# A change to a kernel

A Trainium2 kernel in raw Bass. Each change is traced through the code before it is run; then its result is given, and at the end why.

## The inputs

From the reference program:

~~~python
D_MODEL = 1024
BATCH = 1
SEQ = 256
DEPTH = 2
DEC_BATCH = 1
DEC_SEQ = 32
PAST_LEN = 512
CHUNK = 64
MIX_WIDTH = D_MODEL
C_CONV = MIX_WIDTH // 2
CONV_WIDTH = 31
N_HEADS = 8
HEAD_DIM = (MIX_WIDTH - C_CONV) // N_HEADS
ATT_WIDTH = N_HEADS * HEAD_DIM
N_IDX_HEADS = 8
IDX_DIM = 64
MAX_TOPK = 256
Q_BLOCK = 128
D_FF = 2816
ROPE_THETA = 10000.0
EPS = 1e-6
ATT_SCALE = HEAD_DIM ** -0.5
IDX_SCALE = IDX_DIM ** -0.5
IDX_HEAD_SCALE = N_IDX_HEADS ** -0.5
IN_COLS = 2 * C_CONV + 3 * ATT_WIDTH + N_IDX_HEADS * IDX_DIM + IDX_DIM + N_IDX_HEADS
kernel_name = 'hymba_conformer_dsa_stream_step'
_drawn_inputs = setup_inputs
def setup_inputs(seed: int = 0) -> dict:
    key = jax.random.key(seed)
    ks = jax.random.split(key, 24)
    f32 = jnp.float32
    def nrm(k, shape, scale):
        return jax.random.normal(k, shape, f32) * scale
    def gain(k, shape):
        return 1.0 + 0.02 * jax.random.normal(k, shape, f32)
    return {
        'x_prompt': nrm(ks[0], (BATCH, SEQ, D_MODEL), 1.0),
        'x_sample': nrm(ks[1], (DEC_BATCH, DEC_SEQ, D_MODEL), 1.0),
        'cache_k': nrm(ks[2], (DEPTH, DEC_BATCH, PAST_LEN, N_HEADS, HEAD_DIM), 1.0),
        'cache_v': nrm(ks[3], (DEPTH, DEC_BATCH, PAST_LEN, N_HEADS, HEAD_DIM), 1.0),
        'cache_kidx': nrm(ks[4], (DEPTH, DEC_BATCH, PAST_LEN, IDX_DIM), 1.0),
        'state_conv': nrm(ks[5], (DEPTH, DEC_BATCH, CONV_WIDTH - 1, C_CONV), 0.5),
        'ffn1_norm_pre': gain(ks[6], (DEPTH, D_MODEL)),
        'ffn1_norm_post': gain(ks[7], (DEPTH, D_MODEL)),
        'ffn1_w_up': nrm(ks[8], (DEPTH, D_MODEL, 2 * D_FF), D_MODEL ** -0.5),
        'ffn1_w_down': nrm(ks[9], (DEPTH, D_FF, D_MODEL), D_FF ** -0.5),
        'mix_norm_pre': gain(ks[10], (DEPTH, D_MODEL)),
        'mix_norm_post': gain(ks[11], (DEPTH, D_MODEL)),
        'w_in': nrm(ks[12], (DEPTH, D_MODEL, IN_COLS), D_MODEL ** -0.5),
        'conv_w': nrm(ks[13], (DEPTH, CONV_WIDTH, C_CONV), CONV_WIDTH ** -0.5),
        'conv_b': nrm(ks[14], (DEPTH, C_CONV), 0.02),
        'conv_ln_g': gain(ks[15], (DEPTH, C_CONV)),
        'conv_ln_b': nrm(ks[16], (DEPTH, C_CONV), 0.02),
        'w_out': nrm(ks[17], (DEPTH, MIX_WIDTH, D_MODEL), MIX_WIDTH ** -0.5),
        'ffn2_norm_pre': gain(ks[18], (DEPTH, D_MODEL)),
        'ffn2_norm_post': gain(ks[19], (DEPTH, D_MODEL)),
        'ffn2_w_up': nrm(ks[20], (DEPTH, D_MODEL, 2 * D_FF), D_MODEL ** -0.5),
        'ffn2_w_down': nrm(ks[21], (DEPTH, D_FF, D_MODEL), D_FF ** -0.5),
    }
def setup_inputs(seed=0):
    import zlib
    import numpy as np
    out = dict(_drawn_inputs(seed))
    spreads = {}
    factors = {'ffn2_norm_pre': 3.009, 'ffn2_norm_post': 3.907}
    for name, (base, spread) in spreads.items():
        noise = np.random.default_rng([zlib.crc32(name.encode()), seed]).standard_normal(out[name].shape)
        drawn = base * np.exp(spread * noise) if base else spread * noise
        out[name] = __import__('jax').numpy.asarray(drawn.astype(out[name].dtype))
    for name, factor in factors.items():
        out[name] = (out[name] * factor).astype(out[name].dtype)
    return out
~~~

## The kernel

This version passes the check below. Parts that the changes do not touch are left out, as marked.

~~~python
from contextlib import ExitStack
import numpy as np
import concourse.bass as bass
from concourse import mybir
F32 = mybir.dt.float32
F32R = mybir.dt.float32r
ALU = mybir.AluOpType
ACT = mybir.ActivationFunctionType
P = 128
D = 1024
SEQ = 256
DEC = 32
T = SEQ + DEC
PAST = 512
SKEYS = PAST + DEC
DEPTH = 2
DFF = 2816
KD = D // P
KF = DFF // P
CC = 512
CT = CC // P
TAPS = 31
HIST = TAPS - 1
HEADS = 8
HD = 64
CHUNK = 64
THETA = 10000.0
TOPK_P = min(256, SEQ // 4)
TOPK_S = min(256, SKEYS // 4)
EPS = 1e-6
STRIP = 256
NEG = -1.0e30
BARRED = -1.0e38
# ... lines 34 to 41 stand in the diff
WARM_UP = (512,) * 10
FILL = (512,) * 3
QI_COL = 5 * CC
KI_COL = QI_COL + CC
WIDX = HD + HEADS
EXT = HIST + SEQ + HIST + DEC
CO = EXT - HIST
SAMPLE_AT = SEQ + HIST
U_UP, U_DOWN, U_IN, U_OUT = 4 * UP_STEPS, 24, 24, 8
U_LAYER = 2 * (U_UP + U_DOWN) + U_IN + U_OUT
QUAD = P // 4
TQ = (TAPS + 3) // 4
GROUPS = CC // QUAD
SPAN = CO + 4 * (TQ - 1)
SPAN0 = (0, P, T - P)
KEEP_BUSY = 3
# ... lines 58 to 61 left out
QI, A, G, Q, K, V = 0, 4, 8, 12, 16, 20
# ... lines 63 to 66 left out
def gain(n, l, c):
    return (n * DEPTH + l) * KD + c
def cvec(n, l, ct):
    return 6 * DEPTH * KD + (n * DEPTH + l) * CT + ct
def build(nc, ins, consts, outs):
    (y_prompt, y_sample, prompt_k, prompt_v, prompt_ki, prompt_conv,
     sample_k, sample_v, sample_ki, sample_conv) = outs
    with ExitStack() as ctx:
# ... lines 75 to 77 left out
        at = [0]
        def sb(name, shape, dt=F32):
            size = int(np.prod(shape[1:])) * 4
            t = nc.alloc_sbuf_tensor_at(name, list(shape), dt, offset=BASE + at[0])
            at[0] += (size + 31) // 32 * 32
            assert at[0] <= SIZE - 64, (name, at[0])
            return t
# ... lines 85 to 100 left out
        shared_a = at[0]
        upd = sb("upd", [P, 2 * T])
        tail_at = at[0]
        sil = sb("sil", [P, 2 * T])
        gt = sb("gt", [P, 2 * T])
        g_at = at[0]
        ghi = sb("ghi", [P, KF * T], F32R)
        glo = sb("glo", [P, KF * T], F32R)
        g_end = at[0]
        proj_at = at[0]
        proj = sb("proj", [P, 24 * T])
        ident = sb("ident", [P, P])
# ... lines 113 to 117 left out
        tap4 = sb("tap4", [P, DEPTH * GROUPS * TQ])
# ... lines 119 to 135 left out
        at[0] = g_at
        kTs = sb("kTs", [P, 4, SKEYS])
        rel_at = at[0]
        relS = sb("relS", [P, 2, SKEYS])
        maskS = sb("maskS", [P, SKEYS])
        ropa_at = at[0]
        ropa = sb("ropa", [P, 3, T])
        ropb = sb("ropb", [P, 3, T])
        kc_at = at[0]
        kc = sb("kc", [P, 4, CC])
        at[0] = kc_at
        rep = [sb("rep0", [P, 4, 2, SPAN])]
        kc_end = at[0]
# ... lines 149 to 151 left out
        assert at[0] <= g_end, at[0] - g_end
        at[0] = g_at
        sqx = sb("sqx", [P, KD, T])
        at[0] = rel_at
        prob = sb("prob", [P, 2, SKEYS])
        at[0] = ropa_at
        probP = sb("probP", [P, 4, 384])
        assert at[0] <= kc_at
        at[0] = g_at
        pairT = sb("pairT", [P, 4, 384])
        assert at[0] <= rel_at
        at[0] = proj_at
        krow = sb("krow", [P, 3, CC])
        crow = sb("crow", [HIST, 2, CC])
        assert at[0] <= proj_at + Q * T * 4
        at[0] = proj_at + QI * T * 4
        rep.append(sb("rep1", [P, 4, 2, SPAN]))
        assert at[0] <= proj_at + Q * T * 4
        at[0] = proj_at + Q * T * 4
        kidx = sb("kidx", [P, 4, 2 * HD])
        wtail = sb("wtail", [P, KD, WIDX])
        assert at[0] <= proj_at + K * T * 4
        at[0] = proj_at + K * T * 4
        kiTs = sb("kiTs", [P, SKEYS])
        taprow = sb("taprow", [P, DEPTH, P])
        prow = sb("prow", [120, P])
        assert at[0] <= proj_at + V * T * 4
# ... lines 179 to 184 stand in the diff
        assert at[0] <= g_at
        at[0] = g_at
        xrow = sb("xrow", [P, 3, D])
        fill = sb("fill", [P, 512], F32R)
        gain0 = sb("gain0", [KD, P])
        par0 = sb("par0", [P, KD])
        sqx0 = sb("sqx0", [P, KD, T])
        assert at[0] <= g_end
        ps = ctx.enter_context(nc.psum_tensor("ps", [P, 8 * 512], F32))
        def bank(b, rows=slice(0, P), lo=0, n=T):
            return ps[rows, 512 * b + lo:512 * b + lo + n]
        const_in = sem("const_in")
        ident_in = sem("ident_in")
        taps_in = sem("taps_in")
        taps_T = sem("taps_T")
# ... lines 200 to 212 left out
        x_ready = sem("x_ready")
# ... lines 214 to 229 left out
        y_saved = sem("y_saved")
        acc_ready = sem("acc_ready")
        rcol_ready = sem("rcol_ready")
# ... lines 233 to 299 left out
        xT_done = sem("xT_done")
        xrow_ready = sem("xrow_ready")
        yrow_ready = sem("yrow_ready")
        y_out = sem("y_out")
# ... lines 304 to 312 left out
        def _(sp):
            def load(q, wait, src, n=8):
                sp.wait_ge(lo_ready, wait)
                sp.dma_start(raw[:, q, 0:n, :], src).then_inc(loaded[q], 16)
            def up_step(f, i):
                w = w_of[f % 2][0]
                u = ffn_unit(f)
                load(0, u + 4 * i - 2, strip_view(w, f // 2, 0, D, i * STRIP))
                load(1, u + 4 * i, strip_view(w, f // 2, 0, D, i * STRIP + DFF))
            def down_step(f, i):
                w = w_of[f % 2][1]
                u = ffn_unit(f) + U_UP
                for r in range(6):
                    d, part = divmod(r, 3)
                    load(r % 2, u + 12 * i + 2 * r - 2,
                         strip_view(w, f // 2, part * 8 * P, PARTS[part] * P, (2 * i + d) * STRIP), PARTS[part])
            def in_step(m, i, c0):
                u = mix_unit(m)
                load(0, u + 4 * i - 2, strip_view("w_in", m, 0, D, c0))
                load(1, u + 4 * i, strip_view("w_in", m, 0, D, c0 + STRIP))
            def replicate(b):
                for j in range(4):
                    for g in range(4):
                        sp.dma_start(rep[b][QUAD * j:QUAD * (j + 1), g, :, :],
                                     ext[QUAD * g:QUAD * (g + 1), 2 * b:2 * b + 2, j:j + SPAN]).then_inc(rep_in[b], 16)
            def x_block(b):
                cols = slice(2 * b * P, 2 * (b + 1) * P)
                sp.dma_start(xrow[:, 0:2, cols],
                             ins["x_prompt"][0, :, cols].rearrange("(j p) d -> p j d", p=P)).then_inc(xcol_in[b], 16)
            def first_unit(rel, signal):
                q, half = divmod(rel, 2)
                w = ins["ffn1_w_up"][0].rearrange("(k p) n -> p k n", p=P)
                sp.dma_start(raw[:, q, :, half * P:(half + 1) * P],
                             w[:, :, bass.ds(q * DFF + half * P, P)]).then_inc(signal, 16)
            for f in range(2 * DEPTH):
                if f == 0:
                    x_block(0)
                    sp.dma_start(xrow[0:DEC, 2, :], ins["x_sample"][0]).then_inc(x_in, 16)
# ... lines 351 to 357 left out
                    for n, name in enumerate(("ffn1_norm_pre", "ffn1_norm_post", "mix_norm_pre", "mix_norm_post",
                                              "ffn2_norm_pre", "ffn2_norm_post")):
                        r = gain(n, 0, 0)
                        sp.dma_start(prow[r:r + DEPTH * KD, :],
                                     ins[name].rearrange("l (c p) -> (l c) p", p=P)).then_inc(par_in, 16)
                    for n, name in enumerate(("conv_b", "conv_ln_g", "conv_ln_b")):
                        r = cvec(n, 0, 0)
                        sp.dma_start(prow[r:r + DEPTH * CT, :],
# ... lines 366 to 368 left out
                if f % 2:
                    m = f // 2
                    up_step(f, 1)
                    sp.wait_ge(crow_ready, 2 * m + 2)
                    sp.wait_ge(krow_ready, 3 * m + 3)
                    sp.dma_start(prompt_conv[m, 0], crow[:, 0, :]).then_inc(late_out, 16)
                    sp.dma_start(sample_conv[m, 0], crow[:, 1, :]).then_inc(late_out, 16)
                    sp.dma_start(prompt_k[m, 0].rearrange("(j p) h d -> p j (h d)", p=P), krow[:, 0:2, :]).then_inc(late_out, 16)
                    sp.dma_start(sample_k[m, 0].rearrange("p h d -> p (h d)"), krow[0:DEC, 2, :]).then_inc(late_out, 16)
                with sp.Fori(2 if f % 2 else 1, UP_STEPS) as i:
                    up_step(f, i)
                if f % 2 == 0:
# ... lines 381 to 383 left out
                    sp.wait_ge(lo_ready, ffn_unit(f) + U_UP - 2)
                    sp.dma_start(wtail[:], w_tail).then_inc(tail_in, 16)
                    sp.dma_start(kidx[:, :, 0:HD], kix).then_inc(kidx_in, 16)
                    sp.dma_start(kidx[:, :, HD:2 * HD], kix).then_inc(kidx_in, 16)
                    sp.dma_start(statein[:], ins["state_conv"][m, 0]).then_inc(state_in, 16)
                with sp.Fori(0, 2) as i:
                    down_step(f, i)
                if f % 2 == 0:
                    in_step(m, 0, QI_COL)
                    in_step(m, 1, 0)
                    sp.wait_ge(x_ready, 8 * (3 * m + 1) + 1)
                    sp.dma_start(kc[:], ins["cache_k"][m, 0].rearrange("(j p) h d -> p j (h d)", p=P)).then_inc(kc_in, 16)
                    sp.dma_start(vc[:], ins["cache_v"][m, 0].rearrange("(j p) h d -> p j (h d)", p=P)).then_inc(vc_in, 16)
                    with sp.Fori(2, 5) as i:
                        in_step(m, i, (i - 1) * 2 * STRIP)
                    sp.wait_ge(u_ready, 4 * m + 4)
                    sp.wait_ge(st_ready, m + 1)
                    sp.wait_ge(kcT_done, 4 * m + 4)
                    replicate(0)
                    in_step(m, 5, 4 * 2 * STRIP)
                    replicate(1)
                    u = mix_unit(m) + U_IN
                    for i in range(2):
                        for q in range(2):
                            load(q, u + 4 * i + 2 * q - 2, strip_view("w_out", m, 0, D, (2 * i + q) * STRIP))
                    sp.wait_ge(vrow_ready, 3 * m + 3)
                    sp.wait_ge(kirow_ready, m + 1)
                    sp.dma_start(prompt_v[m, 0].rearrange("(j p) h d -> p j (h d)", p=P), vrow[:, 0:2, :]).then_inc(rows_out, 16)
                    sp.dma_start(sample_v[m, 0].rearrange("p h d -> p (h d)"), vrow[0:DEC, 2, :]).then_inc(rows_out, 16)
                    sp.dma_start(prompt_ki[m, 0].rearrange("(j p) d -> p j d", p=P), kirow[:, 0:2, :]).then_inc(rows_out, 16)
                    sp.dma_start(sample_ki[m, 0], kirow[0:DEC, 2, :]).then_inc(rows_out, 16)
            for half in range(2):
                cols = slice(half * 512, (half + 1) * 512)
# ... lines 417 to 423 stand in the diff
        @block.scalar
        def _(act):
            n_chain = [0]
            def link(ins_):
                n_chain[0] += 1
                ins_.then_inc(act_chain, 1)
                act.wait_ge(act_chain, n_chain[0])
            def split_hi(unit, raw_slot, split_slot, half, raw_count, n=8, old=True):
                act.wait_ge(loaded[raw_slot], 16 * raw_count)
                if old:
                    act.wait_ge(w_used, unit - 3)
                act.activation(whi[:, split_slot, 0:n, :], raw[:, raw_slot, 0:n, half * P:(half + 1) * P],
                               ACT.Copy).then_inc(hi_ready, 1)
            def split_quad(u0, i, rel, down_raw=None, old=True):
                q, half = divmod(rel, 2)
                split_hi(u0 + 4 * i + rel, q, rel, half, u0 // 4 + i + 1, 8, old)
            def split_x(s, hq, g, between=None):
                for c in range(KD):
                    if between is not None:
                        between(c)
                    act.wait_ge(x_ready, 8 * s + c + 1)
                    act.activation(hh[:, c, :], x[:, c, :], ACT.Copy, scale=par[:, g + c:g + c + 1]).then_inc(hh_ready, 1)
                    act.activation(sqx[:, c, :], x[:, c, :], ACT.Square).then_inc(sq_ready, 1)
            def pre_root(s):
                act.wait_ge(sx_done, s + 1)
                act.activation(root[:], bank(6), ACT.Sqrt, bias=epsc[:, 0:1], scale=1.0 / D).then_inc(root_ready, 1)
            def post_root(s, half_step):
                k = 4.0 if half_step else 1.0
                act.wait_ge(ss_done, s + 1)
                act.activation(rcol[:], ps[:].rearrange("p (b n) -> p b n", b=8)[:, 5:8, 0], ACT.Sqrt,
                               bias=epsc[:, 1:2] if half_step else epsc[:, 0:1], scale=k / D).then_inc(root_ready, 1)
            def save_y(s, c, b, slot, unit, scale=1.0):
# ... lines 456 to 458 left out
                act.activation(y[:, bass.ds(c * T, T)], bank(b), ACT.Copy, scale=scale).then_inc(y_saved, 1)
            def sqrt_table():
                link(act.activation(stat[:, 80:81], epsc[:, 0:1], ACT.Sqrt))
            def ffn(f, s):
                u = ffn_unit(f)
                def up_step(i, first):
# ... lines 465 to 474 left out
                    for j in range(2):
                        split_quad(u + 4, i, 2 + j)
                        act.wait_ge(gt_ready, KF * f + 2 * i + j + 1)
                        act.activation(ghi[:, bass.ds((2 * i + j) * T, T)], gt[:, j * T:(j + 1) * T],
                                       ACT.Copy).then_inc(ghi_ready, 1)
# ... lines 480 to 482 left out
                if f == 0:
                    act.wait_ge(par_T, 2)
                    act.activation(par[:], bank(4, n=120), ACT.Copy).then_inc(par_ready, 1)
                    act.wait_ge(taps_T, 1)
                    act.activation(tap4[:], bank(5, n=DEPTH * GROUPS * TQ), ACT.Copy).then_inc(par_ready, 1)
                sqrt_table()
                ud = u + U_UP
                def last_hi_part(unit, half):
                    k = slice(4 * half, 4 * half + 4)
                    if half == 0:
                        act.wait_ge(loaded[1], 16 * (unit // 4 + 1))
                        act.wait_ge(w_used, unit - 3)
                    act.activation(whi[:, 3, k, :], raw[:, 1, k, P:2 * P],
                                   ACT.Copy).then_inc(hi_ready if half else last_hi, 1)
                def ahead(i, j, last):
                    jj = j + 4
                    if jj < 12:
                        r, half = divmod(jj, 2)
                        split_hi(ud + 12 * i + jj, r % 2, jj % 4, half, ud // 4 + 3 * i + r // 2 + 1, PARTS[r % 3])
                    elif not last and jj == 15 and i:
                        last_hi_part(ud + 12 * i + jj, 0)
# ... lines 504 to 509 stand in the diff
                            if j >= 4:
                                c = 4 * i + 2 * d + j - 4
                                g = gain(5, DEPTH - 1, c)
# ... lines 513 to 518 stand in the diff
                    act.activation(wthi[:], wtail[:], ACT.Copy).then_inc(tail_hi, 1)
                down_step(1, f == 2 * DEPTH - 1)
                post_root(s, True)
                if f < 2 * DEPTH - 1:
                    last_hi_part(u + U_UP + 27, 1)
            def save_rows(m, c):
                if c in (1, 2):
                    tt = c - 1
                    act.wait_ge(krow_T, 3 * m + tt + 1)
                    act.activation(krow[:, tt, :], bank(tt, n=CC), ACT.Copy).then_inc(krow_ready, 1)
                if c == 3:
                    act.wait_ge(krow_T, 3 * m + 3)
                    act.activation(krow[0:DEC, 2, :], bank(2, slice(64, 64 + DEC), n=CC), ACT.Copy).then_inc(krow_ready, 1)
                if c in (4, 5):
                    g = c - 4
                    act.wait_ge(crow_T, 2 * m + g + 1)
                    act.activation(crow[:, g, :], bank(2, slice(32 * g, 32 * g + HIST), n=CC), ACT.Copy).then_inc(crow_ready, 1)
            def save_cached(m, c):
# ... lines 537 to 539 left out
                act.activation(kiTs[:, 0:PAST], bank(7, n=PAST), ACT.Copy).then_inc(kiTs_ready, 1)
            def mixer(m, s):
                u = mix_unit(m)
                def save_proj(k, n):
                    act.wait_ge(w_used, u + k + 1)
                    act.activation(proj[:, k * T:(k + 1) * T], bank(PROJ_BANK[k // 4] + k % 4),
                                   ACT.Copy).then_inc(proj_saved, 1)
# ... lines 547 to 551 left out
                act.activation(wiT[HD:WIDX, :], bank(4, slice(HD, WIDX)), ACT.Copy).then_inc(tail_saved, 1)
# ... lines 553 to 558 left out
                act.activation(kiTs[:, PAST:SKEYS], kiT[:, SEQ:T], ACT.Copy).then_inc(kiTs_ready, 1)
# ... lines 560 to 574 left out
                act.activation(ext[:, :, HIST + SEQ:HIST + SEQ + HIST],
                               bank(4, n=CT * HIST).rearrange("p (c t) -> p c t", c=CT), ACT.Copy).then_inc(st_ready, 1)
                for n, hp in enumerate((1, 2, 3, 0)):
                    act.wait_ge(kcT_done, 4 * m + n + 1)
                    act.activation(kTs[:, hp, 0:PAST], bank(4 + hp, n=PAST), ACT.Copy).then_inc(kTs_ready, 1)
# ... lines 580 to 582 left out
                split_next(G)
                gate(0)
                split_next(G + 1)
                gate(1)
                split_next(G + 2)
                split_next(G + 3)
# ... lines 589 to 593 left out
                def save_sample_keys(hp):
                    act.wait_ge(rope_done, 13 * m + 9 + hp + 1)
                    act.activation(kTs[:, hp, PAST:SKEYS], proj[:, (K + hp) * T + SEQ:(K + hp + 1) * T],
                                   ACT.Copy).then_inc(kTs_ready, 1)
# ... lines 598 to 603 left out
                def save_conv(ct):
                    act.wait_ge(conv_done, 4 * m + ct + 1)
                    for src, dst, n in ((0, 0, SEQ), (SAMPLE_AT, SEQ, DEC)):
                        last = act.activation(y[:, ct * T + dst:ct * T + dst + n], bank(5 + 2 * (ct % 2), lo=src, n=n),
# ... lines 608 to 618 left out
                def save_pT(n):
                    act.wait_ge(pT_done, 10 * m + n + 1)
                    if n < 2:
                        act.activation(probT[:, n, 0:512], bank(0, n=512), ACT.Copy)
                        act.activation(probT[0:DEC, n, 512:640], bank(1, slice(0, DEC), n=P),
                                       ACT.Copy).then_inc(pT_ready, 1)
                    else:
                        if n >= 6:
                            act.wait_ge(pv_done, 10 * m + 3 * (n // 2) - 6)
                        act.activation(pairT[:, n % 4, :], bank(0, n=384), ACT.Copy).then_inc(pT_ready, 1)
                def save_att_sample():
                    act.wait_ge(pv_done, 10 * m + 4)
                    act.activation(y[:, 4 * T:8 * T].rearrange("p (c t) -> p c t", c=4)[:, :, SEQ:T],
                                   bank(3, n=P).rearrange("p (c t) -> p c t", c=4), ACT.Copy).then_inc(att_saved, 1)
                def save_att(hp):
                    act.wait_ge(pv_done, 10 * m + (3, 6, 8, 10)[hp])
                    act.activation(y[:, (4 + hp) * T:(4 + hp) * T + SEQ], bank(2 + hp % 2, n=SEQ),
                                   ACT.Copy).then_inc(att_saved, 1)
                    act.wait_ge(att_saved, 5 * m + 2 + hp)
                    act.activation(hh[:, 4 + hp, :], y[:, (4 + hp) * T:(5 + hp) * T], ACT.Copy).then_inc(hh_ready, 1)
# ... lines 639 to 653 left out
                for tt, (t0, k) in enumerate(TOK):
                    last = act.activation(kirow[0:k, tt, :], bank(0, slice(0, k), HD * tt, HD), ACT.Copy)
# ... lines 656 to 686 left out
                for ct in range(CT):
# ... lines 688 to 691 left out
                    act.activation(hh[:, ct, :], y[:, ct * T:(ct + 1) * T], ACT.Copy).then_inc(hh_ready, 1)
# ... lines 693 to 703 left out
            act.dma_start(ident[:], consts["ident"]).then_inc(ident_in, 16)
            def head_hh(c):
                act.wait_ge(x_ready, c + 1)
                act.activation(hh[:, c, :], x[:, c, :], ACT.Copy, scale=par0[:, c:c + 1]).then_inc(hh_ready, 1)
            def head_hi(rel, landed):
                q, half = divmod(rel, 2)
                act.wait_ge(landed, 16)
                act.activation(whi[:, rel, :, :], raw[:, q, :, half * P:(half + 1) * P], ACT.Copy).then_inc(hi_ready, 1)
            act.wait_ge(par_T, 1)
            act.activation(par0[:], bank(3, n=KD), ACT.Copy).then_inc(par_ready, 1)
# ... lines 714 to 717 left out
            for c in range(3, 5):
                head_hh(c)
            head_hi(1, loaded[0])
            for c in range(5, KD):
                head_hh(c)
            head_hi(2, up0_in)
            head_hi(3, loaded[1])
            for c in range(KD):
                act.activation(sqx0[:, c, :], x[:, c, :], ACT.Square).then_inc(sq_ready, 1)
            for l in range(DEPTH):
                if l:
                    split_x(3 * l, 4 * l, gain(0, l, 0))
                ffn(2 * l, 3 * l)
                split_x(3 * l + 1, 4 * l + 1, gain(2, l, 0), between=lambda c: save_cached(l, c))
                mixer(l, 3 * l + 1)
# ... lines 733 to 743 stand in the diff
            def link(ins_):
                n_chain[0] += 1
                ins_.then_inc(dve_chain, 1)
                dve.wait_ge(dve_chain, n_chain[0])
            def split_lo(unit, raw_slot, split_slot, half, n=8):
                dve.wait_ge(hi_ready, unit + 1)
                cols = slice(half * P, (half + 1) * P)
                dve.tensor_tensor(wlo[:, split_slot, 0:n, :], raw[:, raw_slot, 0:n, cols],
                                  whi[:, split_slot, 0:n, :].bitcast(F32), ALU.subtract).then_inc(lo_ready, 1)
            def split_quad(u0, i, rel):
                q, half = divmod(rel, 2)
                split_lo(u0 + 4 * i + rel, q, rel, half)
            def low_x(hq, g, c):
                dve.wait_ge(hh_ready, 8 * hq + c + 1)
                dve.scalar_tensor_tensor(out=hl[:, c, :], in0=x[:, c, :], scalar=par[:, g + c:g + c + 1],
# ... lines 759 to 783 left out
            def residual(s, g, hq_next, g_next, last=None):
# ... lines 785 to 787 left out
                dve.reciprocal(rcol[:], rcol[:]).then_inc(rcol_ready, 1)
# ... lines 789 to 792 left out
                dve.wait_ge(y_saved, 8 * s + 8)
                dve.wait_ge(rb_done, s + 1)
                chain = {}
                def gained(c):
                    if c >= 2:
                        dve.wait_ge(x_ready, 8 * (s + 1) + c - 1)
                    dve.scalar_tensor_tensor(out=upd[:, (c % 2) * T:(c % 2 + 1) * T], in0=y[:, c * T:(c + 1) * T],
                                             scalar=par[:, g + c:g + c + 1], in1=bank(6, lo=8),
# ... lines 801 to 803 left out
                def add(c):
                    dve.wait_ge(dve_chain, chain[c])
                    dve.tensor_tensor(x[:, c, :], x[:, c, :], upd[:, (c % 2) * T:(c % 2 + 1) * T],
                                      ALU.add).then_inc(x_ready, 1)
# ... lines 808 to 819 left out
            def ffn(f, s, g, hq_next, g_next):
# ... lines 821 to 855 left out
                def down_step(i, last):
                    for d in range(2):
                        for j in range(6):
# ... lines 859 to 862 left out
                            r, half = divmod(jj % 12, 2)
# ... lines 864 to 869 left out
                down_step(1, f == 2 * DEPTH - 1)
                last = None
                if f < 2 * DEPTH - 1:
                    last = (ffn_unit(f + 1) if f % 2 else mix_unit(f // 2), f + 1)
                residual(s, g, hq_next, g_next, last)
            def mixer(m, s, g, hq_next, g_next):
# ... lines 876 to 894 left out
                def glu_gate(k):
                    dve.wait_ge(w_used, u + G + k + 1)
                    dve.tensor_tensor(bank(k), bank(k), rinv[:], ALU.mult).then_inc(glu_r, 1)
                def glu_close(k):
# ... lines 899 to 903 left out
                    dve.tensor_tensor(ext[:, k, EXT - DEC:EXT], bank(k, lo=SEQ, n=DEC), a[:, SEQ:T],
# ... lines 905 to 940 left out
                dve.tensor_copy(rtok[:, 0:2], bank(1, lo=24, n=2))
                link(dve.tensor_copy(rtok[0:DEC, 2:3], bank(1, slice(0, DEC), 26, 1)))
                for tt, (t0, n) in enumerate(TOK):
                    last = dve.tensor_scalar(wrow[0:n, 8 * tt:8 * tt + 8], bank(1, slice(0, n), 8 * tt, 8),
                                             rtok[0:n, tt:tt + 1], rtok[0:n, tt:tt + 1], ALU.mult, ALU.mult)
# ... lines 946 to 952 left out
                for h in range(HEADS):
# ... lines 954 to 956 left out
                    for a, b, w0 in ((0, P, 0), (P, 384, 8)):
                        src = bank(INDEX_BANKS[h % 4], lo=a, n=b - a)
# ... lines 959 to 1034 left out
                for tt, (t0, n) in enumerate(TOK):
                    dve.wait_ge(vrow_T, 3 * m + tt + 1)
                    dve.tensor_scalar(vrow[0:n, tt, :], bank(1 + tt, slice(0, n), n=CC), rtok[0:n, tt:tt + 1], None,
# ... lines 1038 to 1054 left out
                def add_channels(half):
                    dve.wait_ge(yc_saved, 4 * m + 2 * half + 2)
                    dst = accx if half else acc
                    dve.tensor_tensor(dst[:], y[:, 2 * half * T:(2 * half + 1) * T],
                                      y[:, (2 * half + 1) * T:(2 * half + 2) * T], ALU.add).then_inc(yc_pair, 1)
                def add_deviations(half):
                    dve.wait_ge(csq_ready, 4 * m + 2 * half + 2)
                    dve.wait_ge(mu_done, m + 1)
                    dst = accx if half else acc
                    dve.tensor_tensor(dst[:], sq[:, 0, :], sq[:, 1, :], ALU.add).then_inc(csq_pair, 1)
# ... lines 1065 to 1101 left out
            def head_copy(c):
                dve.wait_ge(x_T, c + 1)
                dve.tensor_copy(x[:, c, :], bank(HEAD_BANK[c % 4])).then_inc(x_ready, 1)
            def head_hl(c):
                dve.wait_ge(hh_ready, c + 1)
                dve.wait_ge(x_ready, c + 1)
# ... lines 1108 to 1117 left out
            head_copy(4)
            head_hl(3)
            head_copy(5)
            split_quad(0, 0, 1)
            head_copy(6)
            head_hl(4)
            head_copy(7)
            for c in range(5, KD):
                head_hl(c)
            split_quad(0, 0, 2)
            split_quad(0, 0, 3)
            for l in range(DEPTH):
                ffn(2 * l, 3 * l, gain(1, l, 0), 4 * l + 1, gain(2, l, 0))
                mixer(l, 3 * l + 1, gain(3, l, 0), 4 * l + 3, gain(4, l, 0))
                following = (4 * l + 4, gain(0, l + 1, 0)) if l < DEPTH - 1 else (None, None)
                ffn(2 * l + 1, 3 * l + 2, gain(5, l, 0), *following)
# ... lines 1134 to 1140 stand in the diff
                                         in1=piece, op0=ALU.mult, op1=ALU.add).then_inc(yrow_ready, 1)
        @block.gpsimd
        def _(pool):
            def split_lo(unit, raw_slot, split_slot, half):
                pool.wait_ge(hi_ready, unit + 1)
                cols = slice(half * P, (half + 1) * P)
                pool.tensor_tensor(wlo[:, split_slot, :, :], raw[:, raw_slot, :, cols],
                                   whi[:, split_slot, :, :].bitcast(F32), ALU.subtract).then_inc(lo_ready, 1)
            def step(u0, i):
                for rel in range(4):
                    split_lo(u0 + 4 * i + rel, rel // 2, rel, rel % 2)
            pool.memset(taprow[:], 0.0).then_inc(taprow_zero, 1)
            pool.wait_ge(taprow_zero, 1)
            pool.wait_ge(lo_ready, 4)
            for l in range(DEPTH):
                for q in range(TQ):
# ... lines 1157 to 1160 left out
            for name, dst in (("swap", swap), ("cosT", cosT), ("sinT", sinT), ("stack", stack)):
                pool.dma_start(dst[:], consts[name]).then_inc(const_in, 16)
# ... lines 1163 to 1169 left out
            for m in range(DEPTH):
# ... lines 1171 to 1179 left out
                if m:
                    pool.wait_ge(rope_done, 13 * m)
                pool.tensor_tensor(cosR[:], cosT[:], rinv[:], ALU.mult).then_inc(cos_ready, 1)
                pool.tensor_tensor(sinR[:], sinT[:], rinv[:], ALU.mult).then_inc(cos_ready, 1)
                with pool.Fori(1, 6) as i:
                    step(u + 4, i)
                conv_weights(m, 2)
                conv_weights(m, 3)
        @block.tensor
        def _(pe):
            def triple(out, slot, k, hi, lo, start, stop):
                pe.matmul(out, wlo[:, slot, k, :], hi, start=start, stop=False)
                pe.matmul(out, whi[:, slot, k, :], lo, start=False, stop=False)
                return pe.matmul(out, whi[:, slot, k, :], hi, start=False, stop=stop)
            def sum_squares(s):
                pe.wait_ge(accx_ready, s + 1)
                pe.matmul(bank(6), ones[:], accx[:], start=True, stop=True).then_inc(sx_done, 1)
            def sum_y(s, cached=None, rows=None):
                pe.wait_ge(acc_ready, 9 * s + 9)
                for j, t0 in enumerate(SPAN0):
                    pe.matmul(bank(5 + j, n=1), acc[:, t0:t0 + P], ones[:, 0:1], start=True, stop=False)
                pe.wait_ge(ysq_ready, 8 * s + 8)
                for j, t0 in enumerate(SPAN0):
                    last = pe.matmul(bank(5 + j, n=1), ysq[:, T + t0:T + t0 + P], ones[:, 0:1], start=False, stop=True)
                last.then_inc(ss_done, 1)
                if s == 3 * DEPTH - 1:
                    return
                if rows is not None:
                    pe.wait_ge(y_saved, 8 * s + 7)
                    for tt, (t0, n) in enumerate(TOK):
                        for c in range(4):
                            o = (K + c) * T + t0
                            if tt < 2:
                                last = pe.transpose(bank(tt, slice(0, n), c * P, P), proj[:, o:o + n], ident[:])
                            else:
                                last = pe.matmul(bank(2, slice(64, 64 + n), c * P, P), proj[:, o:o + n], ident[:],
                                                 start=True, stop=True)
                        last.then_inc(krow_T, 1)
                pe.wait_ge(rcol_ready, s + 1)
                for j, t0 in enumerate(SPAN0):
                    last = pe.transpose(bank(6, lo=8 + t0, n=P), rcol[:, j:j + 1].to_broadcast([P, P]), ident[:])
                last.then_inc(rb_done, 1)
                if rows is not None:
                    for g, c0 in enumerate((SEQ, EXT - HIST)):
                        for ct in range(CT):
                            last = pe.matmul(bank(2, slice(32 * g, 32 * g + HIST), ct * P, P), ext[:, ct, c0:c0 + HIST], ident[:],
                                             start=True, stop=True)
                        last.then_inc(crow_T, 1)
                if cached is not None:
                    pe.wait_ge(kidx_in, 32 * (cached + 1))
                    for j in range(4):
                        last = pe.transpose(bank(7, n=P, lo=P * j), kidx[:, j, :], ident[:])
                    last.then_inc(kidx_T, 1)
                for _ in range(KEEP_BUSY):
                    pe.matmul(bank(5, n=P), ones[:], ident[:], start=True, stop=True)
# ... lines 1235 to 1267 left out
                            pe.wait_ge(hl_ready, 8 * hq + n + 1)
                        last = triple(bank(banks[rel]), rel, k, hh[:, k, :], hl[:, k, :], False, n == KD - 1)
                    last.then_inc(w_used, 1)
                    if rel == (3 if m is None else 2) and s is not None:
                        sum_squares(s)
            def up_step(f, i, second=False):
                u = ffn_unit(f)
                for rel in range(4):
                    if second and f % 2 and rel < 3:
                        if rel < 2:
                            pe.wait_ge(krow_ready, 3 * (f // 2) + rel + 1)
                        else:
                            pe.wait_ge(crow_ready, 2 * (f // 2) + 2)
                    pe.wait_ge(lo_ready, u + 4 * i + rel + 1)
                    if rel == 3 or not second:
                        pe.wait_ge(gr_ready if rel < 2 else up_ready, KF * f + 2 * i + rel % 2 - 1)
# ... lines 1284 to 1289 stand in the diff
                    for part in range(3):
                        for col in range(2):
                            j = 6 * d + 2 * part + col
                            pe.wait_ge(lo_ready, ud + 12 * i + j + 1)
                            if part == 0:
                                if first:
                                    pe.wait_ge(gr_ready if d == 0 else up_ready, KF * f + KF)
                                else:
# ... lines 1298 to 1303 stand in the diff
                                              glo[:, kk * T:(kk + 1) * T], kk == 0, kk == KF - 1)
                            last.then_inc(w_used, 1)
            def x_chunk(c):
                if c % 2 == 0:
                    pe.wait_ge(xcol_in[c // 2], 16)
                if c >= 4:
                    pe.wait_ge(x_ready, c - 3)
                for tt, (t0, n) in enumerate(TOK):
                    last = pe.transpose(bank(HEAD_BANK[c % 4], lo=t0, n=n), xrow[0:n, tt, c * P:(c + 1) * P], ident[0:n, 0:n])
                last.then_inc(x_T, 1)
            def keep_warm():
                for n in FILL:
                    pe.matmul(bank(7, n=n), fill[:, 0:P], fill[:, 0:n], start=True, stop=True)
            def head_step():
                banks = (4, 5, 7, 3)
                def part(rel, k):
# ... lines 1320 to 1326 left out
                for k in range(AHEAD):
                    part(0, k)
# ... lines 1329 to 1331 left out
                for k in range(AHEAD):
                    part(1, k)
                for k in range(AHEAD, KD):
                    for rel in range(2):
                        last = part(rel, k)
                        if k == KD - 1:
                            last.then_inc(w_used, 1)
                for rel in range(2, 4):
                    pe.wait_ge(lo_ready, rel + 1)
                    for k in range(KD):
                        last = part(rel, k)
                    last.then_inc(w_used, 1)
                sum_squares(0)
            def ffn(f, s, hq):
# ... lines 1346 to 1352 left out
                if f == 0:
                    pe.wait_ge(par_in, 16 * 9)
                    pe.transpose(bank(4, n=120), prow[:], ident[0:120, 0:120]).then_inc(par_T, 1)
                    pe.wait_ge(taps_in, 16 * TQ * DEPTH)
                    for l in range(DEPTH):
                        last = pe.transpose(bank(5, lo=l * P, n=P), taprow[:, l, :], ident[:])
# ... lines 1359 to 1362 left out
            def mixer(m, s, hq):
# ... lines 1364 to 1375 left out
                def index_logits(h0):
# ... lines 1377 to 1379 left out
                    for lo, n, keys in ((0, P, P), (P, SEQ, SEQ)):
                        for h in heads:
                            r = slice((h % 2) * HD, (h % 2 + 1) * HD)
                            q0 = (QI + h // 2) * T + lo
                            last = pe.matmul(bank(INDEX_BANKS[h % 4], lo=lo, n=n), proj[r, q0:q0 + P], kiT[r, 0:keys],
                                             start=True, stop=True)
                            if lo:
# ... lines 1387 to 1408 left out
                for half in range(2):
                    o = bank(5, slice(half * HD, (half + 1) * HD))
                    pe.matmul(o, ident[0:HD, 0:HD], ropa[0:HD, 0, :], start=True, stop=False)
# ... lines 1412 to 1422 left out
                for tt, (t0, n) in enumerate(TOK):
                    pe.transpose(bank(1, slice(0, n), 8 * tt, 8), wiT[HD:WIDX, t0:t0 + n], ident[HD:WIDX, HD:WIDX])
                    last = pe.matmul(bank(1, slice(0, n), 24 + tt, 1), rinv[HD:HD + 1, t0:t0 + n], ones[HD:HD + 1, 0:1],
# ... lines 1426 to 1446 left out
                for ct in range(CT):
                    last = pe.transpose(bank(4, lo=HIST * ct, n=HIST), statein[:, ct * P:(ct + 1) * P],
                                        ident[0:HIST, 0:HIST])
                last.then_inc(st_T, 1)
                pe.wait_ge(kc_in, 16 * (m + 1))
                for hp in (1, 2, 3, 0):
                    if hp == 0:
                        pe.wait_ge(st_ready, m + 1)
                    for j in range(4):
                        last = pe.transpose(bank(4 + hp, lo=j * P, n=P), kc[:, j, hp * P:(hp + 1) * P], ident[:])
                    last.then_inc(kcT_done, 1)
                for k in range(4):
                    pe.wait_ge(proj_saved, 8 * m + k + 1)
                    in_unit(G + k, k)
# ... lines 1461 to 1516 left out
                def logits_pair(n):
# ... lines 1518 to 1523 left out
                    for lo, keys in ((0, P), (P, SEQ)):
                        for odd in range(2):
                            r = slice(odd * HD, (odd + 1) * HD)
                            last = pe.matmul(bank(4 + 2 * odd, lo=lo, n=keys), proj[r, q0 + lo:q0 + lo + P], proj[r, k0:k0 + keys],
                                             start=True, stop=True)
                            if lo:
                                last.then_inc(s_done, 1)
                def turn(n):
# ... lines 1532 to 1535 left out
                    elif n < 4:
                        pe.wait_ge(pT_ready, 6 * m + min(n, 2))
                    elif n % 2:
# ... lines 1539 to 1541 left out
                    if n < 2:
                        for j in range(4):
                            pe.transpose(bank(0, lo=j * P, n=P), prob[:, n, j * P:(j + 1) * P], ident[:])
                        last = pe.transpose(bank(1, slice(0, DEC), n=P), prob[:, n, PAST:SKEYS], ident[:])
                    else:
                        for j in range(3):
                            last = pe.transpose(bank(n % 2, lo=j * P, n=P), probP[:, n % 4, j * P:(j + 1) * P], ident[:])
                    last.then_inc(pT_done, 1)
                def values(n):
# ... lines 1551 to 1568 left out
                    else:
# ... lines 1570 to 1575 left out
                        for lo, j, a0 in ((0, 0, 0), (P, 0, P), (P, 1, 2 * P)):
                            for odd in range(2):
                                r = slice(odd * HD, (odd + 1) * HD)
                                hc = slice((2 * hp + odd) * HD, (2 * hp + odd + 1) * HD)
                                last = pe.matmul(bank(b, r, lo, P), vrow[:, j, hc], pairT[:, (n + odd) % 4, a0:a0 + P],
# ... lines 1581 to 1594 left out
                for tt, (t0, n) in enumerate(TOK):
                    for c in range(4):
                        o = (V + c) * T + t0
                        last = pe.transpose(bank(1 + tt, slice(0, n), c * P, P), proj[:, o:o + n], ident[:])
                    last.then_inc(vrow_T, 1)
                for tt, (t0, k) in enumerate(TOK):
                    last = pe.transpose(bank(0, slice(0, k), HD * tt, HD), kiT[0:HD, t0:t0 + k], ident[0:HD, 0:HD])
# ... lines 1602 to 1635 left out
                for rel in range(4):
                    pe.wait_ge(lo_ready, uo + 4 + rel + 1)
                    for k in range(KD):
                        last = triple(bank(rel), rel, k, hh[:, k, :], hl[:, k, :], k == 0, k == KD - 1)
                    last.then_inc(w_used, 1)
                sum_y(s, rows=m)
            pe.wait_ge(zeros_ready, 1)
            for n in WARM_UP:
                pe.matmul(bank(7, n=n), fill[:, 0:P], fill[:, 0:n], start=True, stop=True)
            pe.wait_ge(ident_in, 16)
            pe.wait_ge(gain0_in, 16)
            pe.transpose(bank(3, n=KD), gain0[:], ident[0:KD, 0:KD]).then_inc(par_T, 1)
            pe.wait_ge(x_in, 16)
            pe.wait_ge(ms_ready, 1)
            for l in range(DEPTH):
                ffn(2 * l, 3 * l, 4 * l)
# ... lines 1652 to 1671 stand in the diff
                    o = (4 * half + c) * T + SPAN0[tt]
                    last = pe.transpose(bank(OUT_BANK_Y[n], lo=c * P, n=P), y[:, o:o + P], ident[:])
                last.then_inc(yT_done, 1)
_INS = ["x_prompt", "x_sample", "cache_k", "cache_v", "cache_kidx", "state_conv", "ffn1_norm_pre",
        "ffn1_norm_post", "ffn1_w_up", "ffn1_w_down", "mix_norm_pre", "mix_norm_post", "w_in", "conv_w", "conv_b",
        "conv_ln_g", "conv_ln_b", "w_out", "ffn2_norm_pre", "ffn2_norm_post", "ffn2_w_up", "ffn2_w_down"]
_OUTS = [(1, SEQ, D), (1, DEC, D), (DEPTH, 1, SEQ, HEADS, HD), (DEPTH, 1, SEQ, HEADS, HD), (DEPTH, 1, SEQ, HD),
         (DEPTH, 1, HIST, CC), (DEPTH, 1, DEC, HEADS, HD), (DEPTH, 1, DEC, HEADS, HD), (DEPTH, 1, DEC, HD),
         (DEPTH, 1, HIST, CC)]
def shape_constants():
    f = np.float32
    pos = np.concatenate([np.arange(SEQ), PAST + np.arange(DEC)]).astype(f)
    inv = (f(1.0) / (f(THETA) ** (np.arange(0, HD, 2).astype(f) / f(HD)))).astype(f)
    angle = (pos[:, None] * inv[None, :]).astype(f)
    half = np.arange(P) % (HD // 2)
# ... lines 1687 to 1692 left out
    return {"ident": np.eye(P, dtype=f), "swap": swap, "stack": np.tile(np.eye(DEC, dtype=f), (4, 1)),
# ... lines 1694 to 1711 left out
~~~

## The check

Each version is built for the chip and then run in the instruction-level simulator with its race detector on. The run must end, and the outputs must be finite and agree with the reference within bounds. A version can fail by a data race, a semaphore race, a deadlock, NaN or inf, wrong values, a read of memory that it has not written, or a refusal by the build. The simulator fills memory that was never written with NaN and refuses most reads of bytes that still belong to an earlier tile.

## Change 1, to the kernel above

~~~diff
--- before.py
+++ after.py
@@ -34,8 +34,8 @@
 TAKEN = -3.0e38
 assert TOPK_P % 8 == 0 and TOPK_S % 8 == 0
 TOK = [(0, 128), (128, 128), (256, 32)]
-OUT_BANK_X = (4, 0, 1, 4, 0, 1)
-OUT_BANK_Y = (2, 3, 5, 6, 7, 2)
+OUT_BANK_X = (4, 5, 6, 7, 4, 5)
+OUT_BANK_Y = (0, 1, 2, 3, 4, 0)
 UP_STEPS = DFF // STRIP
 HEAD_BANK = (0, 1, 2, 6)
 AHEAD = 4
@@ -179,6 +179,9 @@
         at[0] = proj_at + V * T * 4
         wthi = sb("wthi", [P, KD, WIDX], F32R)
         wtlo = sb("wtlo", [P, KD, WIDX], F32R)
+        assert at[0] <= proj_at + 24 * T * 4
+        at[0] = proj_at + G * T * 4
+        xout = sb("xout", [P, 3, D])
         assert at[0] <= proj_at + 24 * T * 4
         at[0] = shared_a
         probT = sb("probT", [P, 2, 640])
@@ -417,7 +420,7 @@
                 for tt, (t0, n) in enumerate(TOK):
                     sp.wait_ge(yrow_ready, 3 * half + tt + 1)
                     dst = y_prompt[0, t0:t0 + n, cols] if tt < 2 else y_sample[0, :, cols]
-                    sp.dma_start(dst, xrow[P - n:P, tt, cols]).then_inc(y_out, 16)
+                    sp.dma_start(dst, xout[P - n:P, tt, cols]).then_inc(y_out, 16)
             sp.wait_ge(y_out, 16 * 6)
             sp.wait_ge(rows_out, 16 * 4 * DEPTH)
             sp.wait_ge(late_out, 16 * 4 * DEPTH)
@@ -504,6 +507,11 @@
                     elif not last:
                         r, half = divmod(jj - 12, 2)
                         split_hi(ud + 12 * i + jj, r % 2, jj % 4, half, ud // 4 + 3 * i + 3 + r // 2 + 1, 8)
+                def save_x(n):
+                    half, tt = divmod(n, 3)
+                    act.wait_ge(xT_done, n + 1)
+                    act.activation(xout[:, tt, half * 512:(half + 1) * 512], bank(OUT_BANK_X[n], n=512),
+                                   ACT.Copy).then_inc(xrow_ready, 1)
                 def down_step(i, last):
                     for d in range(2):
                         for j in range(6):
@@ -513,6 +521,9 @@
                                 save_y(s, c, 2 * d + j - 4, j - 4, ud + 12 * i + 6 * d + j,
                                        par[:, g:g + 1] if f == 2 * DEPTH - 1 else 1.0)
                             ahead(i, 6 * d + j, last)
+                            if last and d:
+                                for n in ((0, 1), (2, 3), (), (), (4, 5), ())[j]:
+                                    save_x(n)
                 down_step(0, False)
                 if f % 2 == 0:
                     act.wait_ge(tail_in, 16 * (f // 2 + 1))
@@ -733,11 +744,6 @@
                 split_x(3 * l + 2, 4 * l + 3, gain(4, l, 0), between=lambda c: save_rows(l, c))
                 act.wait_ge(rows_out, 16 * 4 * (l + 1))
                 ffn(2 * l + 1, 3 * l + 2)
-            for n in range(6):
-                half, tt = divmod(n, 3)
-                act.wait_ge(xT_done, n + 1)
-                act.activation(xrow[:, tt, half * 512:(half + 1) * 512], bank(OUT_BANK_X[n], n=512),
-                               ACT.Copy).then_inc(xrow_ready, 1)
         @block.vector
         def _(dve):
             n_chain = [0]
@@ -1134,7 +1140,7 @@
             dve.wait_ge(rcol_ready, 3 * DEPTH)
             for n in range(6):
                 half, tt = divmod(n, 3)
-                piece = xrow[:, tt, half * 512:(half + 1) * 512]
+                piece = xout[:, tt, half * 512:(half + 1) * 512]
                 dve.wait_ge(yT_done, n + 1)
                 dve.wait_ge(xrow_ready, n + 1)
                 dve.scalar_tensor_tensor(out=piece, in0=bank(OUT_BANK_Y[n], n=512), scalar=rcol[:, tt:tt + 1],
@@ -1284,6 +1290,16 @@
                     for k in range(KD):
                         last = triple(bank(rel), rel, k, hh[:, k, :], hl[:, k, :], k == 0, k == KD - 1)
                     last.then_inc(w_used, 1)
+            def turn_x(n):
+                half, tt = divmod(n, 3)
+                if n == 0:
+                    pe.wait_ge(x_ready, 8 * 3 * DEPTH)
+                elif n == 4:
+                    pe.wait_ge(xrow_ready, 2)
+                for c in range(4):
+                    last = pe.transpose(bank(OUT_BANK_X[n], lo=c * P, n=P),
+                                        x[:, 4 * half + c, SPAN0[tt]:SPAN0[tt] + P], ident[:])
+                last.then_inc(xT_done, 1)
             def down_step(f, s, i, first):
                 ud = ffn_unit(f) + U_UP
                 for d in range(2):
@@ -1298,6 +1314,9 @@
                                     pe.wait_ge(y_saved, 8 * s + 4 * i + 2 * d + col - 3)
                             if first and d == 0 and col == 0:
                                 pe.wait_ge(glo_ready, KF * f + 8 * part + PARTS[part])
+                            if f == 2 * DEPTH - 1 and i and d and col == 0:
+                                for n in ((0, 1, 2, 3), (4, 5), ())[part]:
+                                    turn_x(n)
                             for k in range(PARTS[part]):
                                 kk = 8 * part + k
                                 last = triple(bank(2 * d + col), j % 4, k, ghi[:, kk * T:(kk + 1) * T],
@@ -1652,20 +1671,12 @@
                 mixer(l, 3 * l + 1, 4 * l + 1)
                 ffn(2 * l + 1, 3 * l + 2, 4 * l + 3)
             s = 3 * DEPTH - 1
-            pe.wait_ge(x_ready, 8 * 3 * DEPTH)
             for n in range(6):
                 half, tt = divmod(n, 3)
-                if n >= 3:
-                    pe.wait_ge(xrow_ready, n - 2)
-                else:
-                    pe.wait_ge(y_saved, 8 * s + 6)
-                for c in range(4):
-                    last = pe.transpose(bank(OUT_BANK_X[n], lo=c * P, n=P), x[:, 4 * half + c, SPAN0[tt]:SPAN0[tt] + P], ident[:])
-                last.then_inc(xT_done, 1)
                 if n == 0:
+                    pe.wait_ge(y_saved, 8 * s + 7)
+                elif n == 3:
                     pe.wait_ge(y_saved, 8 * s + 8)
-                elif n == 2:
-                    pe.wait_ge(rcol_ready, s + 1)
                 elif n == 5:
                     pe.wait_ge(yrow_ready, 1)
                 for c in range(4):
~~~

### Trace

1. The diff, hunk by hunk.
   - `OUT_BANK_X` becomes (4,5,6,7,4,5) and `OUT_BANK_Y` becomes (0,1,2,3,4,0).
   - A new SBUF buffer `xout` [P,3,D] is placed at `proj_at + G * T * 4`.
   - The SP output DMAs read `xout` instead of `xrow`.
   - Act gains `save_x(n)`: wait `xT_done`, copy a bank to `xout`, increment `xrow_ready`. It is called in the last down step (i=1, d=1) at j=0, 1 and 4.
   - Act's old six copies at the tail go away, with their `xT_done` waits.
   - DVE's final `piece` is in `xout`.
   - PE gains `turn_x(n)`, called in f=3, i=1, d=1 at parts 0 and 1. The old tail transposes go, along with the waits `xrow_ready, n - 2`, `y_saved, 8 * s + 6` and `rcol_ready, s + 1`. The tail now waits `y_saved` 8s+7 at n=0, 8s+8 at n=3 and `yrow_ready` 1 at n=5.

2. Space and placement of `xout`. T=288, so one proj slot is 1152 bytes and G=8 gives an offset of 9216. The size is 3*1024*4 = 12288, so it spans bytes 9216 to 21504 of proj. The region ends at 24*1152 = 27648, so the assert holds. The assert checks only this end, not the neighbours.

3. Which buffers share those bytes? `kidx`, `wtail` (from 13824), `kiTs` (from 18432) and part of `taprow` lie there, and so does the end of `rep1` (9216 to 11072). Printed loads into `wtail` and `kidx` occur under `if f % 2 == 0`, so none starts in f=3. The `wtail` reader `wthi` is guarded the same way. These are mixer or start-up data. Their consumers precede the `x_ready` count of 48 through the mixer's residual chain. No new exposure appears there.

4. `krow` starts at `proj_at`: [P,3,512] takes 6144 bytes, 0 to 6144. `crow` is [HIST,2,CC] and takes 2*512*4 = 4096, so 6144 to 10240. Does it meet `xout`? Yes: bytes 9216 to 10240 lie in both. In `crow` this is columns 256 to 511 of index 1, on partitions 0 to 29. In `xout` it is tt=0, columns 0 to 255. The assert after `crow` compares with Q (13824), not with G (9216), so it does not catch the overlap.

5. Who still uses `crow` in f=3? SP, after `up_step(f, 1)`, runs `sp.dma_start(sample_conv[m, 0], crow[:, 1, :]).then_inc(late_out, 16)` with m=1. It reads exactly the overlapped index. The only printed wait on that completion is SP's own `sp.wait_ge(late_out, 16 * 4 * DEPTH)` at the kernel end, after the output DMAs.

6. Who writes the overlapped bytes? `save_x(0)`, half=0, tt=0: `act.activation(xout[:, tt, half * 512:(half + 1) * 512], ...)`, bytes 9216 to 11264 on all 128 partitions. Its one explicit wait is `xT_done` 1. PE raises that after `x_ready` 48, set by the residual of s=4, before f=3's up projection ends. The weight chain then orders PE behind loads issued by SP after the `crow` DMA. Does that order the completion? The Trainium skill's DMA page says completion is not FIFO per issuing engine, that descriptors on one engine start in order but do not finish writing in order, and that the full semaphore count is what orders. For a source read, a later descriptor on one engine implies an earlier one's read is done. However, transfers use different engine sets: 30 partitions give at most k=15 or fewer engines, and the raw loads give 16. A program-level order by semaphore is absent.

7. Could Act have waited on `late_out` elsewhere? The printed call before the last ffn is `act.wait_ge(rows_out, 16 * 4 * (l + 1))`. That counts v and ki rows, not `late_out`. For m=0 some wait must precede the mixer's reuse of proj in layer 1, and that is among lines left out. It could only cover the first four DMAs. The m=1 `crow` DMA is issued inside f=3 after `crow_ready`, so a wait for it would have to stand in ffn's omitted lines, where nothing before the change reused `crow`. The suspicion therefore stands on the printed lines.

8. PSUM in the last down step. PE's d=1 triples write banks 2 and 3, while `turn_x` writes 4 to 7. `turn_x(4)` and `turn_x(5)` reuse banks 4 and 5 after `xrow_ready` 2, which `save_x(0)` and `save_x(1)` give at j=0. Bank reuse between Act reads and PE writes is closed by that line.

9. Then `sum_y(5)` writes column 0 of banks 5, 6 and 7. `save_x(2)` and `save_x(3)` precede `save_y` of c=6 on Act's FIFO, so banks 6 and 7 are free by `y_saved` 8s+7. Bank 5 is read by `save_x(5)` at j=4, after `save_y` for c=6. PE waits `acc_ready, 9 * s + 9` before touching bank 5. Whether the ninth increment needs the eighth y is decided in DVE lines left out, so this is a possible second hazard, undecided.

10. Deadlock question: Act blocks in `save_x(0)` at j=0 for PE to arrive at d=1, part 0. That needs `lo_ready` for j=6, whose hi split came from `ahead` at index 2, earlier on Act. `turn_x(4)` at j=8 needs only `save_x(1)` at j=6 on Act. `x_ready` reaches 8 at the head plus 8 for each residual s=0..4, which is 48. No cycle results.

11. Tail y turns. Banks 0 and 1 were saved by y 5 and 6 of this step; bank 2 by the seventh, bank 3 by the eighth. The waits 8s+7 at n=0 and 8s+8 at n=3 match. Bank 4 at n=4 follows `save_x(4)`, since the eighth save is later on Act. Bank 0 at n=5 waits `yrow_ready` 1. `rcol` is awaited by DVE's `dve.wait_ge(rcol_ready, 3 * DEPTH)`. `xout` is written by Act under `xrow_ready` n+1 before DVE reads it, and rows P-n to P match SPAN0's last start of 160. Values and coverage agree.

12. Forecast: the tail rearrangement is consistent, but `xout` reuses 1024 bytes per partition of `crow` while the `sample_conv` DMA of the last layer has no awaited completion before Act's `save_x(0)`. Real timing may leave the value intact, yet the unordered read and write should be reported by the race detector. The bank 5 question ranks behind it and is of the same kind.

Verdict before the run: it fails with a data race (chance of passing: 14 in 100).

### Result

The version failed with a data race.

~~~text
PsumBankConflict: PSUM bank conflict (core 0): PE WRITE(ps) and the earlier Activation READ(ps) both use PSUM bank 5, partitions 0-31, and nothing orders them: the earlier instruction is Activation instruction #935 and engine PE is only synchronized with Activation instructions through #932.
Prior Instruction I-2316 : ACT Activation wait:S[xT_done]>=6 out=[dt.float32@xout_117_set+2560:[[3072, 128], [1, 512]]] in=[dt.float32@ps_set+2560:[[4096, 128], [1, 512]], 0, 1, 0] func=ActivationFunctionType.Copy  update:S[xrow_ready]++1
Current Instruction I-11025 :  PE Matmult wait:S[acc_ready]>=54 out=[dt.float32@ps_set+2560:[[4096, 128], [1, 1]]] in=[dt.float32@ones_70_set:[[128, 128], [1, 1]], dt.float32@acc_60_set:[[288, 128], [1, 128]]] start_tensor_calc=True stop_tensor_calc=False tile_size=(128, 128) tile_position=(0, 0) 
~~~

## Trying a fix

Step 9 found this. Activation #935 waits `xT_done` 6, so it is `save_x(5)`. PE's `acc_ready` 54 is 9*5+9 in `sum_y(5)`, and it covers Activation only through #932. PE needs `save_x(5)`'s completion, `xrow_ready` 6, before it writes banks 5 to 7.

~~~diff
--- before.py
+++ after.py
@@ -1203,4 +1203,6 @@
             def sum_y(s, cached=None, rows=None):
                 pe.wait_ge(acc_ready, 9 * s + 9)
+                if s == 3 * DEPTH - 1:
+                    pe.wait_ge(xrow_ready, 6)
                 for j, t0 in enumerate(SPAN0):
                     pe.matmul(bank(5 + j, n=1), acc[:, t0:t0 + P], ones[:, 0:1], start=True, stop=False)
~~~

Six `save_x` calls raise `xrow_ready` to exactly 6, so the wait covers the reads of banks 5, 6 and 7. All six `turn_x` calls precede it on PE, and `save_x(5)` needs nothing from `sum_y(5)`, so no cycle arises. Later raw loads sharing the rings of the `crow` read probably order it before `save_x(0)`, so that suspicion weighs little. A hidden fault in the tail remains possible. Chance of passing: 90 in 100.

The patched version passed the check.

The run confirms that `xrow_ready` 6 orders `save_x(5)` before `sum_y(5)`, so the patch cures the fault; the patched version was not run on a chip. It keeps the early turns, and PE now waits for the last copy of x before the first matmuls of `sum_y(5)`. Moving `(4, 5)` in the `save_x` tuple to j=3, ahead of `save_y` for c=6, would likely serve too, but rests on left-out DVE lines.

## Why change 1 failed

The Trainium skill's PSUM page has the rule: a TensorE write and a ScalarE read of one bank and quadrant must be ordered. Before the change the x turns followed `sum_y` on PE and used banks 4, 0 and 1, so no copy of x read the banks that `sum_y` writes. On a chip an overlap raises `PSUM_COLLISION` and mostly spoils the read; this was not run.

The trace in hindsight. The verdict was right but for a wrong first cause: step 12 ranks the `crow` overlap above bank 5. Step 9 names the true pair but leaves it "undecided", resting on left-out DVE lines; the result settles that doubt.

Step 6 is right that the engine sets differ, 15 against 16, but false in what it draws from that, "A program-level order by semaphore is absent". By the Trainium skill's DMA page 30 partitions give k=15, the lowest-numbered 15 of the 16 that a 128-partition raw load uses. Within one ring a later packet's write comes after an earlier packet's read. Later raw loads on SP's queue, awaited by Act, therefore imply that the `crow` read has finished (taking `strip_view`, left out, to be partition-outermost).

Step 12 is false in "should be reported by the race detector": the message names bank 5, and the patched version passes with the 1024-byte overlap in place. Step 7 also leaned on left-out lines.

To carry over. When PSUM reads are moved ahead of an existing write to the same bank, check that the writer's waits cover the last of those reads; a wait on a neighbouring chain may stop a few instructions short.
